# A change to a kernel

A Trainium2 kernel in raw Bass. Each change is traced through the code before it is run; then its result is given, and at the end why.

## The inputs

From the reference program:

~~~python
D_MODEL = 1024
BATCH = 1
SEQ = 256
DEPTH = 1
EPS = 1e-6
HG_HEADS = 8
HG_KDIM = 128
HG_VDIM = 128
HG_CHUNK = 64
HG_WIDTH_K = HG_HEADS * HG_KDIM
HG_WIDTH_V = HG_HEADS * HG_VDIM
MLA_HEADS = 8
MLA_Q_RANK = 384
MLA_KV_RANK = 256
MLA_NOPE = 128
MLA_ROPE = 64
MLA_VDIM = 128
MLA_QK_DIM = MLA_NOPE + MLA_ROPE
ROPE_THETA = 10000.0
Q_BLOCK = 128
N_BRANCH = 2
IN_SPLITS = (HG_WIDTH_K, HG_WIDTH_K, HG_WIDTH_V, HG_WIDTH_V, MLA_Q_RANK, MLA_KV_RANK, MLA_ROPE, D_MODEL, D_MODEL)
IN_COLS = sum(IN_SPLITS)
N_GROUPS = 8
EXPERTS_PER_GROUP = 8
N_EXPERTS = N_GROUPS * EXPERTS_PER_GROUP
TOP_K_IN_GROUP = 2
EXPERT_FF = 512
MOE_BLOCK = 128
HEAD_DIM = 64
MOBA_HEADS = 8
MOBA_BLOCK = 256
MOBA_TOPK = 3
MOBA_Q_CHUNK = 8
DSA_HEADS = 8
DSA_TOPK = 256
DSA_Q_CHUNK = 16
IDX_HEADS = 8
IDX_DIM = 64
MEM_LEN = 256
X_HEADS = 4
X_HEAD_DIM = 128
RMS_EPS = 1e-6
N_BRANCH_2 = 3
MOBA_W = MOBA_HEADS * HEAD_DIM
DSA_W = DSA_HEADS * HEAD_DIM
X_W = X_HEADS * X_HEAD_DIM
NEG_INF = -jnp.inf
def setup_inputs(seed=0):
    out = dict(first_inputs(seed))
    for name, value in second_inputs(seed + 1).items():
        if name != "x":
            out[name + "_2"] = value
    return out
def setup_inputs(seed=0):
    import zlib
    import numpy as np
    out = dict(_drawn_inputs(seed))
    spreads = {}
    factors = {'hg_out_norm_w': 3.606,
     'mla_q_norm_w': 8.0,
     'mla_kv_norm_w': 6.854,
     'router_group_b': 3.869,
     'router_expert_b': 8.0,
     'g_in_2': 5.936,
     'b_merge_2': 8.0,
     'g_mem_2': 8.0}
    for name, (base, spread) in spreads.items():
        noise = np.random.default_rng([zlib.crc32(name.encode()), seed]).standard_normal(out[name].shape)
        drawn = base * np.exp(spread * noise) if base else spread * noise
        out[name] = __import__('jax').numpy.asarray(drawn.astype(out[name].dtype))
    for name, factor in factors.items():
        out[name] = (out[name] * factor).astype(out[name].dtype)
    return out
~~~

## The kernel

This version passes the check below. Parts that the changes do not touch are left out, as marked.

~~~python
from contextlib import ExitStack
import numpy as np
import concourse.bass as bass
from concourse import mybir
F32 = mybir.dt.float32
F32R = mybir.dt.float32r
I32 = mybir.dt.int32
U32 = mybir.dt.uint32
ALU = mybir.AluOpType
ACT = mybir.ActivationFunctionType
AX = mybir.AxisListType
P = 128
S = 256
NT = S // P
D = 1024
KC = D // P
EPS = 1e-6
NEG = -1e30
USED = -3e38
# ... lines 20 to 25 left out
MLA_SCALE = 192 ** -0.5
NG, NE_G, FF = 8, 8, 512
NEXP = NG * NE_G
CAP = 32
EG = 4
GROUPS = NEXP // EG
SEL = 128
TOPK = 64
# ... lines 34 to 41 stand in the diff
    c = np.zeros((P, NCONST), np.float32)
    i = np.arange(P)
    row, col = i[:, None], i[None, :]
# ... lines 45 to 47 left out
    for n, b in enumerate(LEVELS):
        pair = (row // (2 * b) == col // (2 * b)) & (row % (2 * b) < b) & (col % (2 * b) >= b)
# ... lines 50 to 57 stand in the diff
    for t in range(NT):
        ang = ((i + t * P).astype(np.float32)[:, None] * inv).astype(np.float64)
# ... lines 60 to 95 left out
def plan():
    p = []
    def proj(*names):
        p.extend(("proj", n, "P") for n in names)
# ... lines 100 to 126 left out
    turn(1, 2, "wa1")
    p.append(("normal", 2, ""))
# ... lines 129 to 136 stand in the diff
    p.append(("stats", "mid", ""))
    proj("xk", "xv")
# ... lines 139 to 171 left out
USE, FULL_AT = {}, {}
# ... lines 173 to 175 left out
    for name, arg, regions in PLAN:
# ... lines 177 to 182 left out
        USE[name, arg] = use
# ... lines 184 to 190 left out
CHUNKS_G = [("w1", 0), ("w1", 1), ("w3", 0), ("w3", 1), ("w2", 0), ("w2", 1)]
NC_G = len(CHUNKS_G)
PAIRS = GROUPS // 2
def build(nc, ins, out):
    with ExitStack() as ctx:
        def sb(name, shape, dt=F32):
            return ctx.enter_context(nc.sbuf_tensor(name, shape, dt))
        def sem(name):
            return ctx.enter_context(nc.semaphore(name))
        ring = sb("ring", [P, SLOTS, SLOT])
        X = sb("X", [P, NT, D])
        consts = sb("consts_sb", [P, NCONST])
        arena = sb("arena", [P, 14 * 2048])
        small = sb("small", [P, 512])
# ... lines 205 to 211 stand in the diff
            n = int(np.prod(shape))
            ap = arena[:, a * 2048 + off:a * 2048 + off + n]
            if len(shape) == 1:
                return ap
            names = "abcd"[:len(shape)]
            kw = {names[i]: shape[i] for i in range(len(shape))}
            return ap.rearrange(f"p ({' '.join(names)}) -> p {' '.join(names)}", **kw)
        hT = area(12, KC, S)
# ... lines 220 to 231 left out
        obT, Y = area(4, KC, S), area(7, KC, S)
        xn = area(0, NT, D)
        xnf = area(0, NT, D)
        held = [area(2, EG, 2048), ring[:, 0:2, :].rearrange("p a (h n) -> p (a h) n", h=2),
                ring[:, 2:4, :].rearrange("p a (h n) -> p (a h) n", h=2), area(6, EG, 2048)]
        xs = [area(10, KC, SEL, off=1024 * i) for i in range(2)]
        gs, hid, hidT = area(11, FF), area(11, FF, off=512), area(11, 4, P, off=1024)
        selTs = area(11, S, off=1536)
        ysb = area(13, D)
        selA = area(12, NT, EG, CAP, off=1088)
        selW = area(12, NT, EG, CAP, off=1344)
        L = area(12, NT, 72)
        lrow = area(12, NT, 8, off=256)
        PAD = NEXP + EG
        M, W, pos = area(12, NT, NEXP, off=512), area(12, NT, PAD, off=640), area(12, NT, PAD, off=776)
        memT = area(1, KC, S)
        mem = area(13, NT, D)
        xm, xo = area(0, NT, D), area(5, NT, D)
# ... lines 250 to 265 left out
        ps = {"P0": ctx.enter_context(nc.psum_tensor("psP0", [P, 1024], F32)),
              "P1": ctx.enter_context(nc.psum_tensor("psP1", [P, 1024], F32)),
              "A": ctx.enter_context(nc.psum_tensor("psA", [P, 1024], F32)),
              "B": ctx.enter_context(nc.psum_tensor("psB", [P, 1024], F32))}
        ident = consts[:, C_ID:C_ID + P]
        caus = consts[:, C_CAUS:C_CAUS + P]
        eps = consts[:, C_EPS:C_EPS + 1]
        full = {r: sem(f"full_{r}") for r in ps}
        empty = {r: sem(f"empty_{r}") for r in ps}
        landed = [sem(f"landed_{i}") for i in range(SLOTS)]
        landed2 = [sem(f"landed2_{i}") for i in range(SLOTS)]
# ... lines 277 to 283 stand in the diff
        lb_diff, lb_sig = sem("lb_diff"), sem("lb_sig")
        angles, sines = sem("angles"), sem("sines")
        hg_sig, hg_ready = sem("hg_sig"), sem("hg_ready")
        o_sq, o_done = sem("o_sq"), sem("o_done")
        sm_max, sm_exp, probs = sem("sm_max"), sem("sm_exp"), sem("probs")
        roped = sem("roped")
        relus = sem("relus")
        rt_max, rt_exp, rt_mask = sem("rt_max"), sem("rt_exp"), sem("rt_mask")
        rt_max2, rt_exp2 = sem("rt_max2"), sem("rt_exp2")
        rounds_ready = sem("rounds_ready")
# ... lines 294 to 299 stand in the diff
        gate_read, hid_ready, turned, hidT_ready = sem("gate_read"), sem("hid_ready"), sem("turned"), sem("hidT_ready")
        no_rows = sem("no_rows")
        y_copied, scattered, added = sem("y_copied"), sem("scattered"), sem("added")
        o_summed, index_added = sem("o_summed"), sem("index_added")
# ... lines 304 to 310 left out
        def wait_full(e, key, region=None):
            for r, n in USE[key].items():
                if region in (None, r):
                    e.wait_ge(full[r], n)
        def wait_empty(e, key, region=None):
            for r, n in USE[key].items():
                if region in (None, r):
                    e.wait_ge(empty[r], n)
        def region_of(key):
            return list(USE[key])[0]
        def may_fill(e, key, region=None):
            for r, n in USE[key].items():
                if region in (None, r) and n > 1:
                    e.wait_ge(empty[r], n - 1)
        def bc(ap, shape, axis):
            return ap.unsqueeze(axis).broadcast_to(shape)
# ... lines 327 to 330 left out
        def unit_ap(name):
            slot, _, _, (_, _, _, cols, kc) = unit_at[name]
            return ring[:, slot, 0:kc * cols].rearrange("p (k n) -> p k n", k=kc)
        def wait_unit(e, name):
            e.wait_ge(unit_at[name][1], unit_at[name][2])
# ... lines 336 to 341 left out
        def moe_tensor(pe):
            zG, zU = ps["P0"][:, 0:512], ps["P0"][:, 512:1024]
            zY, zA, zH, zS = ps["P1"], ps["A"], ps["B"][:, 0:512], ps["B"][:, 512:768]
            def gather():
                for k in range(KC):
# ... lines 347 to 353 stand in the diff
                wait_chunk(pair, c)
                for k in range(4):
                    for j in range(EG):
                        mm = pe.matmul(z[j * CAP:(j + 1) * CAP, :], x[:, 4 * half + k, j * CAP:(j + 1) * CAP],
# ... lines 358 to 360 left out
            def down(pair, c, half):
# ... lines 362 to 369 left out
                mm.then_inc(used, 1)
            def scatter(parts):
                for n in parts:
# ... lines 373 to 386 stand in the diff
                    pair = pe.snap(r * PAIRS + q)
# ... lines 388 to 396 stand in the diff
                        up(pair, c + 1, zG, xs[u], 1)
                        pe.wait_ge(hid_ready, it + 1)
                        up(pair, c + 2, zU, xs[u], 0)
                        pe.wait_ge(added, it * 4 + 2)
# ... lines 401 to 405 left out
                        pe.wait_ge(selW_ready, it + 1)
                        for t in range(NT):
                            mm = pe.transpose(zS[:, t * P:(t + 1) * P], selW[:, t].rearrange("p j c -> p (j c)"), ident)
# ... lines 409 to 421 stand in the diff
            pe.wait_ge(added, last * 4 + 2)
            scatter((2, 3))
            return rounds
        def moe_scalar(act):
# ... lines 426 to 428 left out
            with act.Fori(0, rounds) as r:
                with act.Fori(0, GROUPS) as g:
# ... lines 431 to 438 left out
                    act.wait_ge(used, it * NC_G + 6)
                    act.wait_ge(scattered, it * 4 + 4)
                    act.activation(ysb, ps["P1"][:, :], ACT.Copy).then_inc(y_copied, 1)
# ... lines 442 to 481 stand in the diff
            link(tt(small[:, 218:220], small[:, 216:218], e2, ALU.mult))
            for t in range(NT):
                link(dve.tensor_scalar(one0[:, t, :], one0[:, t, :], small[:, 216 + t:217 + t], None, ALU.mult))
                link(dve.scalar_tensor_tensor(out=one1[:, t, :], in0=one1[:, t, :], scalar=small[:, 218 + t:219 + t],
# ... lines 486 to 525 stand in the diff
                        it = dve.snap((r * PAIRS + q) * 2 + u)
                        first = q * (2 * EG) + u * EG
                        add(it, 0, 1)
                        dve.wait_ge(sel_ready, it + 1)
                        w4 = W[:, :, bass.ds(first, EG)].unsqueeze(3).broadcast_to([P, NT, EG, CAP])
# ... lines 531 to 542 stand in the diff
            return rounds
        @block.sync
        def _(sp):
# ... lines 546 to 558 left out
            for n in range(len(UNITS_1)):
                if n == 2:
                    sp.dma_start(consts[:, C_CAUS:], ins["consts"][:, C_CAUS:]).then_inc(masks_in, 16)
                if UNITS_1[n][0] == "wb0":
                    wait_full(sp, ("cnorm", 0))
# ... lines 564 to 587 stand in the diff
            sp.wait_ge(rounds_ready, 1)
            rounds = sp.value_load(ints[0:1, 2:3], min_val=0, max_val=S // CAP - 1) + 1
# ... lines 590 to 593 left out
            for n in range(len(UNITS_2)):
                if n < SLOTS:
                    sp.wait_ge(used, rounds * (GROUPS * NC_G) - (2 if n < 2 else 1))
                if UNITS_2[n][0] == "um":
# ... lines 598 to 604 stand in the diff
        def _(pool):
            pool.wait_ge(rounds_ready, 1)
# ... lines 607 to 609 left out
        def _(pe):
            def transposes(key, src_of, region, n, done=True):
                may_fill(pe, key, region)
                for i in range(n):
                    mm = pe.transpose(ps[region][:, i * P:(i + 1) * P], src_of(i), ident)
                mm.then_inc(full[region], 1)
            def proj(key, name, lhs_of, rhs_of, kc, outs):
                may_fill(pe, key)
                r = region_of(key)
                for o in range(len(outs(ps[r]))):
                    dst = outs(ps[r])[o]
                    for k in range(kc):
                        mm = pe.matmul(dst, lhs_of(o, k), rhs_of(o, k), start=(k == 0), stop=(k == kc - 1))
                mm.then_inc(full[r], 1)
# ... lines 624 to 631 left out
            def token_major(key, name, src, kc=8, w=None, cols=512):
                w = unit_ap(name) if w is None else w
                proj(key, name, lambda o, k: src[:, k, o * P:(o + 1) * P],
                     lambda o, k: w[:, k], kc, rows_out(cols))
            rope_n = {"iq": 1, "ik": 1, "dq": 2, "dk": 3, "mq": 4, "mk": 5}
            for name, arg, _ in PLAN:
                key = (name, arg)
# ... lines 639 to 654 stand in the diff
                        feature_major(key, arg, hT)
# ... lines 656 to 676 left out
                    elif arg in ("wb0", "wb1"):
# ... lines 678 to 691 stand in the diff
                        token_major(key, arg, hT)
# ... lines 693 to 851 left out
        def _(act):
            n_seq = [0]
            def link(i):
                n_seq[0] += 1
                i.then_inc(act_seq, 1)
                act.wait_ge(act_seq, n_seq[0])
# ... lines 858 to 860 left out
            def square_sums(src, junk, n, col, width):
                for t in range(NT):
                    i = act.activation(junk(t), src(t), ACT.Square, accum_out=small[:, col + t:col + t + 1])
                    if t == NT - 1:
                        link(i)
                act.activation(small[:, col + 2:col + 4], small[:, col:col + 2], ACT.Sqrt, bias=eps,
                               scale=1.0 / width).then_inc(roots, 1)
            def evac_copy(key, dst, region=None, view=None, func=ACT.Copy, **kw):
                r = region or region_of(key)
                act.wait_ge(full[r], USE[key][r])
                act.activation(dst, view(ps[r]), func, **kw).then_inc(empty[r], 1)
            four = lambda z: z[:, :].rearrange("p (c n) -> p c n", c=4)
            rows = lambda z: z[:, :].rearrange("p (t n) -> p t n", t=2)
            for name, arg, _ in PLAN:
                key = (name, arg)
                if name == "norm":
                    if arg == "x":
                        act.wait_ge(consts_in, 16)
                        act.wait_ge(x_in, 32)
# ... lines 880 to 893 stand in the diff
                    act.wait_ge(stream_scaled, 1)
                    square_sums(lambda t: X[:, t, :], lambda t: xm[:, t, :], 3, 32, D)
# ... lines 896 to 985 left out
                elif name == "soft":
# ... lines 987 to 992 left out
                    for i in range(nh):
                        x = act.activation(sbuf[:, i * nk:(i + 1) * nk], sbuf[:, i * nk:(i + 1) * nk], ACT.Exp,
                                           bias=nmax[:, i:i + 1], accum_out=sums[:, i:i + 1])
                    x.then_inc(sm_exp, 1)
                elif name == "probsT":
                    g = arg
                    if SEQ[g] >= 2:
                        wait_full(act, ("pv", AT[SEQ[g] - 2]))
# ... lines 1001 to 1013 stand in the diff
                    wait_empty(act, ("proj", "w20"))
                    wait_empty(act, ("proj", "w21"))
                    square_sums(lambda t: X[:, t, :], lambda t: xo[:, t, :], 4, 48, D)
        @block.vector
        def _(dve):
            n_seq = [0]
            def link(i):
                n_seq[0] += 1
                i.then_inc(dve_seq, 1)
                dve.wait_ge(dve_seq, n_seq[0])
            def tt(o, a, b, op):
                return dve.tensor_tensor(o, a, b, op)
            n_roots = [0]
            def inverse_root(col, n=2):
                n_roots[0] += 1
                dve.wait_ge(roots, n_roots[0])
                link(dve.reciprocal(small[:, col:col + n], small[:, col:col + n]))
            four = lambda z: z[:, :].rearrange("p (c n) -> p c n", c=4)
            rows = lambda z: z[:, :].rearrange("p (t n) -> p t n", t=2)
            def into_T(key, dst, wcol):
                for t, r in enumerate("AB"):
                    dve.wait_ge(full[r], USE[key][r])
                    tt(dst[:, :, t * P:(t + 1) * P], ps[r][:, :].rearrange("p (k n) -> p k n", k=KC),
                       bc(vec[:, wcol:wcol + KC], [P, KC, P], 2), ALU.mult).then_inc(empty[r], 1)
# ... lines 1038 to 1069 left out
            for name, arg, _ in PLAN:
                key = (name, arg)
                if name == "norm" and arg == "x":
# ... lines 1073 to 1102 left out
                    dve.tensor_scalar(rope1[:, 0:2, 32:64], turn.rearrange("p (t i) -> p t i", t=2), top, -top, ALU.min, ALU.max)
                    dve.tensor_scalar(rope1[:, 2:4, 32:64], ang.rearrange("p (t i) -> p t i", t=2), top, -top,
# ... lines 1105 to 1118 stand in the diff
                        i = dve.tensor_scalar(mem[:, t, :], mem[:, t, :], small[:, 18 + t:19 + t], None, ALU.mult)
                    i.then_inc(normed, 1)
# ... lines 1121 to 1136 left out
                elif name == "proj":
# ... lines 1138 to 1162 left out
                    elif arg in ("wa0", "wa1"):
                        i = int(arg[2])
                        wait_full(dve, key)
                        tt(Y[:, 4 * i:4 * i + 4, :], four(ps[r]), GA[:, 4 * i:4 * i + 4, :], ALU.mult).then_inc(empty[r], 1)
                    elif arg in ("wb0", "wb1"):
                        i = int(arg[2])
# ... lines 1169 to 1184 stand in the diff
                        z = rows(ps[r])
                        dve.tensor_scalar(iw[:, :, :], z[:, :, 64:72], 8 ** -0.5, None, ALU.mult)
                        link(rope(z[:, :, 0:64], 1, ikr[:, :, 0:64], ikr[:, :, 64:128], cos2, sin2, (r, USE[key][r])))
# ... lines 1188 to 1219 left out
                        dve.tensor_copy(hattn[:, 2, :, :], ps["A"][:, :].rearrange("p (h n) -> p h n", h=HH)).then_inc(empty["A"], 1)
# ... lines 1221 to 1332 left out
                elif name == "pv":
# ... lines 1334 to 1345 left out
                    else:
                        gate = sg["dg" if kind == "dsa" else "mg"]
                        wait_empty(dve, ("proj", "dg" if kind == "dsa" else "mg"))
# ... lines 1349 to 1354 stand in the diff
                    rounds = experts(dve, link, tt)
                elif name == "final":
                    wait_empty(dve, ("proj", "w20"))
                    wait_empty(dve, ("proj", "w21"))
                    inverse_root(50)
                    dve.wait_ge(row_in, 32)
                    for t in range(NT):
# ... lines 1362 to 1369 stand in the diff
        if tensor != "router":
            w = np.asarray(inputs[tensor])[0][:, c0:c0 + cols]
            given[f"u_{name}"] = np.ascontiguousarray(w.reshape(kc, P, cols).transpose(1, 0, 2)).reshape(P, kc * cols)
    columns = np.zeros((P, 200), np.float32)
# ... lines 1374 to 1380 stand in the diff
    put(V_LB0, inputs["hg_lower_bound"][0], 8)
# ... lines 1382 to 1386 left out
    columns[:, 136:200] = np.asarray(inputs["router_expert_b"])[0]
# ... lines 1388 to 1393 stand in the diff
    from concourse.bass_utils import run_bass_kernel_spmd
    nc = bacc.Bacc("TRN2", target_bir_lowering=False, num_devices=1)
    arrays, ins = {}, {}
    for name, a in laid_out(inputs).items():
        arrays[f"in_{name}"] = a
        ins[name] = nc.dram_tensor(f"in_{name}", a.shape, mybir.dt.from_np(a.dtype), kind="ExternalInput").ap()
# ... lines 1400 to 1403 left out
~~~

## The check

Each version is built for the chip and then run in the instruction-level simulator with its race detector on. The run must end, and the outputs must be finite and agree with the reference within bounds. A version can fail by a data race, a semaphore race, a deadlock, NaN or inf, wrong values, a read of memory that it has not written, or a refusal by the build. The simulator fills memory that was never written with NaN and refuses most reads of bytes that still belong to an earlier tile.

## Change 1, to the kernel above

~~~diff
--- before.py
+++ after.py
@@ -34,8 +34,8 @@
 LEVELS = [1, 2, 4, 8, 16, 32, 64]
 C_ID, C_EPS, C_CAUS, C_LEV = 0, 128, 136, 264
 C_TRI = C_LEV + 128 * (len(LEVELS) + 1)
-C_ONE, C_IOTA, C_IOTA8, C_INVF, C_COS, C_SIN = (C_TRI + x for x in (128, 256, 288, 296, 328, 392))
-NCONST = C_SIN + 64
+C_ONE, C_IOTA, C_IOTA8, C_INVF, C_COS, C_SIN, C_REV8 = (C_TRI + x for x in (128, 256, 288, 296, 328, 392, 456))
+NCONST = C_REV8 + 8
 V_ATT, V_FFN, V_IN2, V_MEM, V_HGN, V_LB0, V_LB1, V_LB, V_OML, V_QN, V_KVN, V_BM = (
     0, 8, 16, 24, 32, 40, 48, 56, 64, 72, 75, 80)
 def shape_constants():
@@ -50,8 +50,9 @@
         c[:, C_LEV + P * (n + 1):C_LEV + P * (n + 2)] = pair
     c[:, C_TRI:C_TRI + P] = row < col
     c[:, C_ONE:C_ONE + P] = 1.0
-    c[:, C_IOTA:C_IOTA + CAP] = np.arange(CAP)
+    c[:, C_IOTA:C_IOTA + CAP] = np.arange(CAP) + 1
     c[:, C_IOTA8:C_IOTA8 + 8] = np.arange(8)
+    c[:, C_REV8:C_REV8 + 8] = 8 - np.arange(8)
     half = 32
     inv = (10000.0 ** (-np.arange(half, dtype=np.float64) / half)).astype(np.float32)
     c[:, C_INVF:C_INVF + half] = inv
@@ -129,8 +130,11 @@
     p.append(("norm", "mem", "AB"))
     p.extend([("probsT", 2, "B"), ("pv", 2, "B")])
     proj("wb0", "wb1")
-    proj("wo0", "wo1")
-    p.append(("norm", "ffn", "AB"))
+    proj("wo0")
+    p.append(("xT", 0, "AB"))
+    proj("wo1")
+    p.append(("xT", 1, "A"))
+    p.append(("xT", 2, "B"))
     proj("rt")
     p.append(("rank", 0, "A"))
     p.append(("moe", 0, ""))
@@ -205,7 +209,7 @@
         columns = sb("columns_sb", [P, 200])
         vec, rbias = columns[:, 0:128], columns[:, 128:200]
         rope1 = sb("rope1", [P, 4, 64])
-        rtw = sb("rtw", [P, KC, 72])
+        rtw = sb("rtw", [P, KC, 72])[:, :, :]
         idx8 = sb("idx8", [P, 8], U32)
         ints = sb("ints", [P, 4], I32)
         def area(a, *shape, off=0):
@@ -277,7 +281,7 @@
         x_in, consts_in, vec_in, mem_in = sem("x_in"), sem("consts_in"), sem("vec_in"), sem("mem_in")
         masks_in = sem("masks_in")
         pos_in = sem("pos_in")
-        row_in = sem("row_in")
+        row_in, x_sum = sem("row_in"), sem("x_sum")
         dve_seq, act_seq = sem("dve_seq"), sem("act_seq")
         squares, roots = sem("squares"), sem("roots")
         normed = sem("normed")
@@ -294,6 +298,7 @@
         chunk_in = [sem(f"chunk_in_{i}") for i in range(4)]
         used = sem("used")
         rt_in = sem("rt_in")
+        rt_scaled, wo_half, ffn_sums, tokens_ready = sem("rt_scaled"), sem("wo_half"), sem("ffn_sums"), sem("tokens_ready")
         sel_ready, pos_step = sem("sel_ready"), sem("pos_step")
         selW_ready, selT_full, selT_copied = sem("selW_ready"), sem("selT_full"), sem("selT_copied")
         gathered, xs_ready = sem("gathered"), sem("xs_ready")
@@ -347,7 +352,8 @@
                     for t in range(NT):
                         mm = pe.matmul(zA[:, k * P:(k + 1) * P], xnf[:, t, k * P:(k + 1) * P],
                                        selA[:, t].rearrange("p j c -> p (j c)"), start=(t == 0), stop=(t == NT - 1))
-                mm.then_inc(gathered, 1)
+                    if k % 4 == 3:
+                        mm.then_inc(gathered, 1)
             def wait_chunk(pair, c):
                 pe.wait_ge(chunk_in[c % 4], pair * 48 + 16 * (c // 4 + 1))
             def up(pair, c, z, x, half):
@@ -373,14 +379,13 @@
                     t, half, c = SCATTER[n]
                     pe.matmul(zA[:, c:c + 512], selTs[:, t * P:(t + 1) * P],
                               ysb[:, half * 512:(half + 1) * 512], start=True, stop=True).then_inc(scattered, 1)
+            wait_empty(pe, ("proj", "rt"))
+            pe.wait_ge(tokens_ready, 1)
+            pe.wait_ge(sel_ready, 1)
             wait_empty(pe, ("rank", 0))
-            wait_empty(pe, ("norm", "ffn"))
-            wait_empty(pe, ("proj", "wo1"))
-            wait_empty(pe, ("proj", "rt"))
+            gather()
             pe.wait_ge(rounds_ready, 1)
             rounds = pe.value_load(ints[0:1, 2:3], min_val=0, max_val=S // CAP - 1) + 1
-            pe.wait_ge(sel_ready, 1)
-            gather()
             pe.wait_ge(no_rows, 1)
             with pe.Fori(0, rounds) as r:
                 with pe.Fori(0, PAIRS) as q:
@@ -388,9 +393,10 @@
                     for u in range(2):
                         it = pe.snap(pair * 2 + u)
                         c = NC_G * u
-                        pe.wait_ge(xs_ready, it + 1)
+                        pe.wait_ge(xs_ready, it * 2 + 1)
                         pe.wait_ge(gate_read, it + 1)
                         up(pair, c, zG, xs[u], 0)
+                        pe.wait_ge(xs_ready, it * 2 + 2)
                         pe.wait_ge(y_copied, it + 1)
                         pe.wait_ge(selT_copied, it + 1)
                         scatter((0, 1))
@@ -409,13 +415,13 @@
                         mm.then_inc(selT_full, 1)
                         pe.wait_ge(hid_ready, it + 2)
                         for f in range(4):
-                            mm = pe.transpose(zH[:, f * P:(f + 1) * P], hid[:, f::4], ident)
+                            mm = pe.transpose(zH[:, f * P:(f + 1) * P], hid[:, f * P:(f + 1) * P], ident)
                         mm.then_inc(turned, 1)
                         pe.wait_ge(hidT_ready, it + 1)
                         down(pair, c + 4, 0)
                         down(pair, c + 5, 1)
             last = pe.snap(rounds * GROUPS)
-            pe.wait_ge(xs_ready, last + 1)
+            pe.wait_ge(xs_ready, last * 2 + 2)
             pe.wait_ge(y_copied, last + 1)
             pe.wait_ge(selT_copied, last + 1)
             scatter((0, 1))
@@ -442,40 +448,51 @@
             return rounds
         def route(dve, link, tt):
             iota8 = consts[:, C_IOTA8:C_IOTA8 + 8]
-            wait_empty(dve, ("proj", "rt"))
+            rev8 = consts[:, C_REV8:C_REV8 + 8]
             oneG, one0, one1 = (area(12, NT, 8, off=o) for o in (320, 336, 352))
             esel = area(12, NT, 8, off=368)
-            m8 = area(12, NT, 8, off=384)
-            m8b = area(12, NT, 8, off=400)
-            fidx = area(12, NT, off=416)
-            prod = area(12, 64, off=1024)
-            def first_of(row, top, t):
-                link(dve.max(top, row))
-                link(dve.max_index(idx8[:, :], top, row))
-                link(dve.tensor_copy(fidx[:, t:t + 1], idx8[:, 0:1]))
-            for t in range(NT):
-                first_of(L[:, t, 0:8], m8[:, t, :], t)
-                link(dve.tensor_scalar(oneG[:, t, :], iota8, fidx[:, t:t + 1], None, ALU.is_equal))
-            dve.tensor_scalar(small[:, 208:210].unsqueeze(2), m8[:, :, 0:1], -1.0, None, ALU.mult).then_inc(rt_max, 1)
-            for t in range(NT):
-                p3 = prod.rearrange("p (e g) -> p e g", g=8)
-                link(tt(p3, L[:, t, 8:72].rearrange("p (g e) -> p e g", g=8), bc(oneG[:, t, :], [P, 8, 8], 1), ALU.mult))
-                link(dve.tensor_reduce(esel[:, t, :], p3, AX.X, ALU.add))
-                first_of(esel[:, t, :], m8[:, t, :], t)
-                link(dve.tensor_scalar(one0[:, t, :], iota8, fidx[:, t:t + 1], None, ALU.is_equal))
-                link(dve.scalar_tensor_tensor(out=esel[:, t, :], in0=one0[:, t, :], scalar=USED, in1=esel[:, t, :],
-                                              op0=ALU.mult, op1=ALU.add))
-                first_of(esel[:, t, :], m8b[:, t, :], t)
-                link(dve.tensor_scalar(one1[:, t, :], iota8, fidx[:, t:t + 1], None, ALU.is_equal))
-            tt(small[:, 212:214].unsqueeze(2), m8b[:, :, 0:1], m8[:, :, 0:1], ALU.subtract).then_inc(rt_max2, 1)
-            link(tt(esel[:, :, :], one0[:, :, :], one1[:, :, :], ALU.add))
-            for t in range(NT):
-                i = tt(M[:, t, :].rearrange("p (g e) -> p g e", g=8), bc(oneG[:, t, :], [P, 8, 8], 2),
-                       bc(esel[:, t, :], [P, 8, 8], 1), ALU.mult)
-            i.then_inc(rt_mask, 1)
+            place = area(12, NT, 8, off=384)
+            rest = area(12, NT, 8, off=400)
+            prod = area(12, NT, 8, 8, off=1600)
+            rev2 = bc(rev8, [P, NT, 8], 1)
+            first = small[:, 222:224]
+            def first_of(row, top, one):
+                link(dve.tensor_reduce(top, row, AX.X, ALU.max))
+                for t in range(NT):
+                    x = dve.scalar_tensor_tensor(out=place[:, t, :], in0=row[:, t, :], scalar=top[:, t:t + 1], in1=rev8,
+                                                 op0=ALU.is_equal, op1=ALU.mult)
+                link(x)
+                link(dve.tensor_reduce(first, place, AX.X, ALU.max))
+                link(tt(one, rev2, bc(first, [P, NT, 8], 2), ALU.is_equal))
+            top_g, top_0, top_1 = small[:, 208:210], small[:, 212:214], small[:, 214:216]
+            first_of(L[:, :, 0:8], top_g, oneG)
+            link(tt(prod, L[:, :, 8:72].rearrange("p t (g e) -> p t e g", g=8), bc(oneG, [P, NT, 8, 8], 2), ALU.mult))
+            link(dve.tensor_reduce(esel, prod, AX.X, ALU.add))
+            first_of(esel, top_0, one0)
+            link(dve.scalar_tensor_tensor(out=rest, in0=one0, scalar=USED, in1=esel, op0=ALU.mult, op1=ALU.add))
+            first_of(rest, top_1, one1)
+            link(tt(esel, one0, one1, ALU.add))
+            tt(M.rearrange("p t (g e) -> p t g e", g=8), bc(oneG, [P, NT, 8, 8], 3), bc(esel, [P, NT, 8, 8], 2),
+               ALU.mult).then_inc(rt_mask, 1)
+            dve.tensor_scalar(small[:, 206:208], top_g, -1.0, None, ALU.mult).then_inc(rt_max, 1)
+            tt(small[:, 216:218], top_1, top_0, ALU.subtract).then_inc(rt_max2, 1)
+            wait_full(dve, ("rank", 0))
+            z = ps["A"]
+            p3 = pos[:, :, 0:NEXP]
+            link(dve.scalar_tensor_tensor(out=p3, in0=z[:, 0:128].rearrange("p (t e) -> p t e", t=NT), scalar=1.0, in1=M,
+                                          op0=ALU.add, op1=ALU.mult))
+            select(dve, tt, slice(0, EG))
+            link(dve.tensor_reduce(small[:, 220:221], z[:, 128:192], AX.X, ALU.max))
+            dve.memset(small[:, 222:223], 0.0).then_inc(empty["A"], 1)
+            link(dve.tensor_scalar(small[:, 220:221], small[:, 220:221], -float(CAP), None, ALU.add))
+            link(dve.tensor_scalar(small[:, 224:232], iota8, float(CAP), small[:, 220:221], ALU.mult, ALU.is_lt))
+            link(dve.tensor_reduce(small[:, 221:222], small[:, 224:232], AX.X, ALU.add))
+            dve.tensor_copy(ints[:, 2:3], small[:, 221:222]).then_inc(rounds_ready, 1)
+        def weigh(dve, link, tt):
+            oneG, one0, one1 = (area(12, NT, 8, off=o) for o in (320, 336, 352))
             dve.wait_ge(rt_exp, 1)
             dve.wait_ge(rt_exp2, 1)
-            gw, e2 = small[:, 210:212], small[:, 214:216]
+            gw, e2 = small[:, 210:212], small[:, 218:220]
             link(dve.tensor_scalar(small[:, 216:218], e2, 1.0, None, ALU.add))
             link(tt(small[:, 216:218], small[:, 216:218], gw, ALU.mult))
             link(dve.reciprocal(small[:, 216:218], small[:, 216:218]))
@@ -486,40 +503,29 @@
                                               in1=one0[:, t, :], op0=ALU.mult, op1=ALU.add))
                 link(tt(W[:, t, 0:NEXP].rearrange("p (g e) -> p g e", g=8), bc(oneG[:, t, :], [P, 8, 8], 2),
                         bc(one1[:, t, :], [P, 8, 8], 1), ALU.mult))
-            wait_full(dve, ("rank", 0))
-            z = ps["A"]
             link(dve.tensor_copy(W[:, :, NEXP:PAD], W[:, :, 0:EG]))
-            p3 = pos[:, :, 0:NEXP]
-            link(dve.tensor_scalar(p3, z[:, 0:128].rearrange("p (t e) -> p t e", t=NT), 1.0, None, ALU.add))
-            link(tt(p3, p3, M, ALU.mult))
-            link(dve.tensor_scalar(p3, p3, -1.0, None, ALU.add))
             link(dve.tensor_scalar(pos[:, :, NEXP:PAD], pos[:, :, 0:EG], -float(CAP), None, ALU.add))
-            link(dve.tensor_reduce(small[:, 220:221], z[:, 128:192], AX.X, ALU.max))
-            link(dve.tensor_scalar(small[:, 220:221], small[:, 220:221], -float(CAP), None, ALU.add))
-            link(dve.tensor_scalar(small[:, 224:232], iota8, float(CAP), small[:, 220:221], ALU.mult, ALU.is_lt))
-            link(dve.tensor_reduce(small[:, 221:222], small[:, 224:232], AX.X, ALU.add))
-            dve.tensor_copy(ints[:, 2:3], small[:, 221:222]).then_inc(rounds_ready, 1)
+        def select(dve, tt, columns):
+            iota = consts[:, C_IOTA:C_IOTA + CAP].unsqueeze(1).unsqueeze(1).broadcast_to([P, NT, EG, CAP])
+            p4 = pos[:, :, columns].unsqueeze(3).broadcast_to([P, NT, EG, CAP])
+            tt(selA, iota, p4, ALU.is_equal).then_inc(sel_ready, 1)
+        def experts(dve, link, tt):
             dve.wait_ge(rounds_ready, 1)
-            dve.memset(small[:, 222:223], 0.0).then_inc(empty["A"], 1)
-        def experts(dve, link, tt):
-            iota = consts[:, C_IOTA:C_IOTA + CAP].unsqueeze(1).unsqueeze(1).broadcast_to([P, NT, EG, CAP])
             rounds = dve.value_load(ints[0:1, 2:3], min_val=0, max_val=S // CAP - 1) + 1
             one_up(dve, "dve")
-            def select(columns):
-                p4 = pos[:, :, columns].unsqueeze(3).broadcast_to([P, NT, EG, CAP])
-                tt(selA, iota, p4, ALU.is_equal).then_inc(sel_ready, 1)
-            def rows(n, x):
-                dve.wait_ge(gathered, n)
-                tt(x, ps["A"][:, :].rearrange("p (k n) -> p k n", k=KC),
-                   bc(vec[:, V_FFN:V_FFN + KC], [P, KC, SEL], 2), ALU.mult).then_inc(xs_ready, 1)
+            def rows(it, x):
+                for h in range(2):
+                    dve.wait_ge(gathered, it * 2 + (h + 1))
+                    tt(x[:, 4 * h:4 * h + 4, :], ps["A"][:, 512 * h:512 * h + 512].rearrange("p (k n) -> p k n", k=4),
+                       bc(vec[:, V_FFN + 4 * h:V_FFN + 4 * h + 4], [P, 4, SEL], 2), ALU.mult).then_inc(xs_ready, 1)
             def add(it, *parts):
                 for n in parts:
                     t, half, c = SCATTER[n]
                     dve.wait_ge(scattered, it * 4 + (n + 1))
                     dst = X[:, t, half * 512:(half + 1) * 512]
                     tt(dst, dst, ps["A"][:, c:c + 512], ALU.add).then_inc(added, 1)
-            select(slice(0, EG))
-            rows(1, xs[0])
+            rows(0, xs[0])
+            weigh(dve, link, tt)
             with dve.Fori(0, rounds) as r:
                 with dve.Fori(0, PAIRS) as q:
                     for u in range(2):
@@ -531,12 +537,12 @@
                         tt(selW, selA, w4, ALU.mult).then_inc(selW_ready, 1)
                         dve.wait_ge(selW_ready, it + 1)
                         dve.wait_ge(pos_step, r + 1)
-                        select(bass.ds(first + EG, EG))
+                        select(dve, tt, bass.ds(first + EG, EG))
                         add(it, 2, 3)
                         dve.wait_ge(used, it * NC_G + 4)
                         dve.wait_ge(gate_read, it + 2)
                         tt(hid, gs, ps["P0"][:, 512:1024], ALU.mult).then_inc(hid_ready, 1)
-                        rows(it + 2, xs[1 - u])
+                        rows(it + 1, xs[1 - u])
                 dve.wait_ge(sel_ready, r * GROUPS + (GROUPS + 1))
                 dve.tensor_scalar(pos, pos, -float(CAP), None, ALU.add).then_inc(pos_step, 1)
             add(dve.snap(rounds * GROUPS), 0, 1, 2, 3)
@@ -564,24 +570,19 @@
                     sp.wait_ge(roped, 1)
                     sp.dma_start(mem[:, :, :], ins["mem_2"][0].rearrange("(t p) d -> p t d", p=P)).then_inc(mem_in, 16)
                 load(UNITS_1, n)
-            sp.dma_start(rtw[:, :, 0:8], ins["router_group_w"][0].rearrange("(p k) n -> p k n", k=KC)).then_inc(rt_in, 16)
-            sp.dma_start(rtw[:, :, 8:72], ins["router_expert_w"][0].rearrange("(p k) n -> p k n", k=KC)).then_inc(rt_in, 16)
+            sp.dma_start(rtw[:, :, 0:8], ins["router_group_w"][0].rearrange("(k p) n -> p k n", p=P)).then_inc(rt_in, 16)
+            sp.dma_start(rtw[:, :, 8:72], ins["router_expert_w"][0].rearrange("(k p) n -> p k n", p=P)).then_inc(rt_in, 16)
             wait_full(sp, ("proj", "wb1"))
             sp.dma_start(wrow, ins["final_norm_w"].unsqueeze(0).broadcast_to([P, D])).then_inc(row_in, 16)
-            ew = {"w1": ins["expert_w1"][0].rearrange("e (p k) n -> p e (k n)", k=KC),
-                  "w3": ins["expert_w3"][0].rearrange("e (p k) n -> p e (k n)", k=KC),
-                  "w2": ins["expert_w2"][0].rearrange("e (p k) n -> p e (k n)", k=4)}
             before_chunk = [("proj", "wb1"), ("proj", "wo0"), ("proj", "wo1"), ("proj", "wo1")]
             def pair_loads(r, q, peeled):
                 for c in range(2 * NC_G):
-                    which, half = CHUNKS_G[c % NC_G]
-                    first = EG * (c // NC_G)
                     if peeled and c < 4:
                         wait_full(sp, before_chunk[c])
                     else:
                         sp.wait_ge(used, r * (GROUPS * NC_G) + q * (2 * NC_G) + (c - 3))
-                    experts_of = slice(first, first + EG) if peeled else bass.ds(q * (2 * EG) + first, EG)
-                    sp.dma_start(held[c % 4], ew[which][:, experts_of, half * 2048:(half + 1) * 2048]).then_inc(chunk_in[c % 4], 16)
+                    src = ins["experts"][c] if peeled else ins["experts"][bass.ds(q * (2 * NC_G) + c, 1)].rearrange("a p n -> p (a n)")
+                    sp.dma_start(held[c % 4].rearrange("p e n -> p (e n)"), src).then_inc(chunk_in[c % 4], 16)
             pair_loads(0, 0, True)
             with sp.Fori(1, PAIRS) as q:
                 pair_loads(0, q, False)
@@ -598,7 +599,7 @@
                     sp.wait_ge(index_added, 6)
                     sp.dma_start(wrow_f, ins["g_final_2"].unsqueeze(0).broadcast_to([P, D])).then_inc(row_in, 16)
                 load(UNITS_2, n)
-            sp.wait_ge(normed, 6)
+            sp.wait_ge(normed, 5)
             sp.dma_start(out[0].rearrange("(t p) d -> p t d", p=P), xo[:, :, :]).then_inc(stored, 16)
             sp.wait_ge(stored, 16)
         @block.gpsimd
@@ -639,16 +640,53 @@
                 if name == "norm":
                     if arg == "x":
                         pe.wait_ge(consts_in, 16)
-                    pe.wait_ge(normed, {"x": 1, "mem": 3, "ffn": 4, "mid": 5}[arg])
-                    src = {"x": xn, "ffn": xnf, "mem": mem, "mid": xm}[arg]
+                    pe.wait_ge(normed, {"x": 1, "mem": 3, "mid": 4}[arg])
+                    src = {"x": xn, "mem": mem, "mid": xm}[arg]
                     for t, r in enumerate("AB"):
                         transposes(key, lambda i, t=t: src[:, t, i * P:(i + 1) * P], r, KC)
+                elif name == "xT":
+                    pass
+                elif name == "proj" and arg == "wo1":
+                    wait_unit(pe, arg)
+                    w, z = unit_ap(arg), ps[region_of(key)]
+                    may_fill(pe, key)
+                    for k in range(KC):
+                        mm = pe.matmul(z[:, 0:512], Y[:, k, 0:P], w[:, k], start=(k == 0), stop=(k == KC - 1))
+                    mm.then_inc(wo_half, 1)
+                    wait_empty(pe, ("proj", "wo0"))
+                    for t, r in enumerate("AB"):
+                        transposes(("xT", 0), lambda i, t=t: X[:, t, i * P:(i + 1) * P], r, 4)
+                    for k in range(KC):
+                        mm = pe.matmul(z[:, 512:1024], Y[:, k, P:S], w[:, k], start=(k == 0), stop=(k == KC - 1))
+                        if k == 3:
+                            pe.wait_ge(x_sum, 1)
+                            may_fill(pe, ("xT", 1), "A")
+                            for i in range(4, KC):
+                                tr = pe.transpose(ps["A"][:, i * P:(i + 1) * P], X[:, 0, i * P:(i + 1) * P], ident)
+                            tr.then_inc(full["A"], 1)
+                    mm.then_inc(full[region_of(key)], 1)
+                elif name == "proj" and arg == "rt":
+                    pe.wait_ge(rt_scaled, 1)
+                    may_fill(pe, key)
+                    z = ps[region_of(key)]
+                    def logits(t):
+                        for k in range(KC):
+                            mm = pe.matmul(z[:, t * 512:t * 512 + 72], hT[:, k, t * P:(t + 1) * P], rtw[:, k],
+                                           start=(k == 0), stop=(k == KC - 1))
+                        return mm
+                    wait_empty(pe, ("xT", 0))
+                    wait_empty(pe, ("xT", 1))
+                    logits(0)
+                    wait_empty(pe, ("proj", "wo1"))
+                    may_fill(pe, ("xT", 2), "B")
+                    for i in range(4, KC):
+                        tr = pe.transpose(ps["B"][:, i * P:(i + 1) * P], X[:, 1, i * P:(i + 1) * P], ident)
+                    tr.then_inc(full["B"], 1)
+                    wait_empty(pe, ("xT", 2))
+                    logits(1).then_inc(full[region_of(key)], 1)
                 elif name == "proj":
                     unit = STEP_UNIT.get(arg, arg)
-                    if unit == "rt":
-                        pe.wait_ge(rt_in, 32)
-                    else:
-                        wait_unit(pe, unit)
+                    wait_unit(pe, unit)
                     if arg == "hf0":
                         wait_empty(pe, ("norm", "x"))
                     if arg in ("hf0", "hf1", "hq0", "hq1", "ga0", "ga1", "gb0", "gb1"):
@@ -678,14 +716,10 @@
                         if arg == "wb0":
                             wait_empty(pe, ("pv", 2))
                         feature_major(key, arg, obT)
-                    elif arg in ("wo0", "wo1"):
-                        if arg == "wo0":
-                            wait_empty(pe, ("proj", "wb0"))
-                            wait_empty(pe, ("proj", "wb1"))
+                    elif arg == "wo0":
+                        wait_empty(pe, ("proj", "wb0"))
+                        wait_empty(pe, ("proj", "wb1"))
                         token_major(key, arg, Y)
-                    elif arg == "rt":
-                        wait_empty(pe, ("norm", "ffn"))
-                        token_major(key, arg, hT, w=rtw, cols=72)
                     elif arg in ("iq", "dq", "dk", "dv", "mq", "mk", "mv"):
                         if arg == "iq":
                             wait_empty(pe, ("norm", "mid"))
@@ -880,14 +914,30 @@
                         square_sums(lambda t: X[:, t, :], lambda t: xn[:, t, :], 0, 0, D)
                         act.wait_ge(lb_diff, 1)
                         act.activation(vec[:, V_LB:V_LB + 8], vec[:, V_LB:V_LB + 8], ACT.Sigmoid).then_inc(lb_sig, 1)
-                    elif arg == "ffn":
-                        wait_empty(act, ("proj", "wo0"))
-                        wait_empty(act, ("proj", "wo1"))
-                        square_sums(lambda t: X[:, t, :], lambda t: xnf[:, t, :], 1, 8, D)
                     elif arg == "mem":
                         act.wait_ge(mem_in, 16)
                         wait_full(act, ("scores", 2))
                         square_sums(lambda t: mem[:, t, :], lambda t: memT[:, :, :].rearrange("p k s -> p (k s)")[:, t * D:(t + 1) * D], 2, 16, D)
+                elif name == "xT":
+                    if arg == 0:
+                        act.activation(small[:, 236:237], eps, ACT.Sqrt)
+                        wait_empty(act, ("proj", "wo0"))
+                        for t in range(NT):
+                            act.activation(xnf[:, t, 0:512], X[:, t, 0:512], ACT.Square, accum_out=small[:, 228 + t:229 + t])
+                        for t, r in enumerate("AB"):
+                            act.wait_ge(full[r], USE[key][r])
+                            act.activation(hT[:, 0:4, t * P:(t + 1) * P], ps[r][:, 0:512].rearrange("p (k n) -> p k n", k=4),
+                                           ACT.Copy).then_inc(empty[r], 1)
+                    elif arg == 1:
+                        act.wait_ge(x_sum, 1)
+                        act.activation(xnf[:, 0, 512:D], X[:, 0, 512:D], ACT.Square, accum_out=small[:, 230:231])
+                        evac_copy(key, hT[:, 4:KC, 0:P], region="A", view=lambda z: z[:, 512:1024].rearrange("p (k n) -> p k n", k=4))
+                    else:
+                        wait_empty(act, ("proj", "wo1"))
+                        act.activation(xnf[:, 1, 512:D], X[:, 1, 512:D], ACT.Square,
+                                       accum_out=small[:, 231:232]).then_inc(squares, 1)
+                        act.wait_ge(ffn_sums, 1)
+                        act.activation(small[:, 10:12], small[:, 232:234], ACT.Sqrt, bias=eps, scale=1.0 / D).then_inc(roots, 1)
                 elif name == "stats":
                     act.wait_ge(added, rounds * (4 * GROUPS) + 4)
                     square_sums(lambda t: X[:, t, :], lambda t: xm[:, t, :], 3, 24, D)
@@ -1001,13 +1051,17 @@
                     evac_copy(key, (prT_1 if g < 3 else prT_2)[:, SEQ[g] % 2],
                               view=lambda z: z[:, :].rearrange("p (b n) -> p b n", b=8))
                 elif name == "rank":
+                    act.wait_ge(ffn_sums, 2)
+                    for t in range(NT):
+                        x = act.activation(xnf[:, t, :], X[:, t, :], ACT.Copy, scale=small[:, 10 + t:11 + t])
+                    x.then_inc(tokens_ready, 1)
                     act.wait_ge(rt_max, 1)
                     for t in range(NT):
-                        x = act.activation(lrow[:, t, :], L[:, t, 0:8], ACT.Exp, bias=small[:, 208 + t:209 + t],
+                        x = act.activation(lrow[:, t, :], L[:, t, 0:8], ACT.Exp, bias=small[:, 206 + t:207 + t],
                                            accum_out=small[:, 210 + t:211 + t])
                     x.then_inc(rt_exp, 1)
                     act.wait_ge(rt_max2, 1)
-                    act.activation(small[:, 214:216], small[:, 212:214], ACT.Exp).then_inc(rt_exp2, 1)
+                    act.activation(small[:, 218:220], small[:, 216:218], ACT.Exp).then_inc(rt_exp2, 1)
                 elif name == "moe":
                     rounds = moe_scalar(act)
                 elif name == "final":
@@ -1105,14 +1159,6 @@
                                       ALU.min, ALU.max).then_inc(angles, 1)
                     dve.wait_ge(lb_sig, 1)
                     link(dve.tensor_scalar(vec[:, V_OML:V_OML + 8], vec[:, V_LB:V_LB + 8], -1.0, 1.0, ALU.mult, ALU.add))
-                elif name == "norm" and arg == "ffn":
-                    inverse_root(10)
-                    for t in range(NT):
-                        i = dve.tensor_scalar(xnf[:, t, :].rearrange("p (k q) -> p k q", k=KC),
-                                              X[:, t, :].rearrange("p (q k) -> p k q", k=KC),
-                                              small[:, 10 + t:11 + t], None, ALU.mult)
-                    i.then_inc(normed, 1)
-                    into_T(key, hT, V_FFN)
                 elif name == "norm" and arg == "mem":
                     inverse_root(18)
                     for t in range(NT):
@@ -1169,16 +1215,21 @@
                         wait_full(dve, key)
                         link(tt(GB[:, 4 * i:4 * i + 4, :], four(ps[r]), GB[:, 4 * i:4 * i + 4, :], ALU.mult))
                         tt(Y[:, 4 * i:4 * i + 4, :], Y[:, 4 * i:4 * i + 4, :], GB[:, 4 * i:4 * i + 4, :], ALU.add).then_inc(empty[r], 1)
-                    elif arg in ("wo0", "wo1", "w20", "w21"):
+                    elif arg == "wo1":
+                        dve.wait_ge(wo_half, 1)
+                        tt(X[:, 0, 512:D], ps[r][:, 0:512], X[:, 0, 512:D], ALU.add).then_inc(x_sum, 1)
+                        wait_full(dve, key)
+                        tt(X[:, 1, 512:D], ps[r][:, 512:1024], X[:, 1, 512:D], ALU.add).then_inc(empty[r], 1)
+                    elif arg in ("wo0", "w20", "w21"):
                         i = int(arg[2])
                         wait_full(dve, key)
                         x = tt(X[:, :, 512 * i:512 * i + 512], rows(ps[r]), X[:, :, 512 * i:512 * i + 512], ALU.add)
                         x.then_inc(empty[r], 1)
                     elif arg == "rt":
                         wait_full(dve, key)
-                        dve.wait_ge(vec_in, 16)
                         for t in range(NT):
-                            x = tt(L[:, t, :], ps[r][:, t * 512:t * 512 + 72], rbias[:, :], ALU.add)
+                            x = dve.scalar_tensor_tensor(out=L[:, t, :], in0=ps[r][:, t * 512:t * 512 + 72], scalar=small[:, 10 + t:11 + t],
+                                                         in1=rbias, op0=ALU.mult, op1=ALU.add)
                         x.then_inc(empty[r], 1)
                     elif arg == "ikw":
                         wait_full(dve, key)
@@ -1349,6 +1400,19 @@
                         c0, n = h0 // 2, nh // 2
                         tt(gate[:, c0:c0 + n, tsl], ps["B"][:, 0:n * P].rearrange("p (h n) -> p h n", h=n),
                            gate[:, c0:c0 + n, tsl], ALU.mult).then_inc(empty["B"], 1)
+                elif name == "xT":
+                    if arg == 0:
+                        dve.wait_ge(rt_in, 32)
+                        tt(rtw, rtw, bc(vec[:, V_FFN:V_FFN + KC], [P, KC, 72], 2), ALU.mult).then_inc(rt_scaled, 1)
+                    elif arg == 2:
+                        wait_full(dve, key)
+                        dve.tensor_copy(hT[:, 4:KC, P:S], ps["B"][:, 512:1024].rearrange("p (k n) -> p k n", k=4)).then_inc(empty["B"], 1)
+                        dve.wait_ge(squares, 1)
+                        tt(small[:, 232:234], small[:, 228:230], small[:, 230:232], ALU.add).then_inc(ffn_sums, 1)
+                        n_roots[0] += 1
+                        dve.wait_ge(roots, n_roots[0])
+                        dve.reciprocal(small[:, 10:12], small[:, 10:12]).then_inc(ffn_sums, 1)
+                        dve.wait_ge(ffn_sums, 2)
                 elif name == "rank":
                     route(dve, link, tt)
                 elif name == "moe":
@@ -1362,8 +1426,7 @@
                         i = dve.scalar_tensor_tensor(out=xo[:, t, :], in0=X[:, t, :], scalar=small[:, 50 + t:51 + t],
                                                      in1=wrow_f, op0=ALU.mult, op1=ALU.mult)
                     i.then_inc(normed, 1)
-_AS_THEY_ARE = ["x", "mem_2", "router_group_w", "router_expert_w", "expert_w1", "expert_w3", "expert_w2", "final_norm_w",
-                "g_final_2"]
+_AS_THEY_ARE = ["x", "mem_2", "router_group_w", "router_expert_w", "final_norm_w", "g_final_2"]
 def laid_out(inputs):
     given = {name: np.ascontiguousarray(inputs[name]) for name in _AS_THEY_ARE}
     for name, tensor, c0, cols, kc in UNITS_1 + UNITS_2:
@@ -1374,7 +1437,7 @@
     def put(at, v, k):
         columns[:, at:at + k] = np.asarray(v).reshape(k, P).T
     put(V_ATT, inputs["attn_norm_w"][0], 8)
-    columns[:, V_FFN:V_FFN + 8] = np.asarray(inputs["ffn_norm_w"])[0].reshape(P, 8)
+    put(V_FFN, inputs["ffn_norm_w"][0], 8)
     put(V_IN2, inputs["g_in_2"][0], 8)
     put(V_MEM, inputs["g_mem_2"][0], 8)
     put(V_HGN, inputs["hg_out_norm_w"][0], 1)
@@ -1388,6 +1451,13 @@
     given["columns"] = columns
     given["places"] = np.ascontiguousarray(np.asarray(inputs["positions"])[0].reshape(NT, P).T)
     given["consts"] = shape_constants()
+    stream = np.empty((GROUPS, NC_G, P, EG, 2048), np.float32)
+    for c, (which, half) in enumerate(CHUNKS_G):
+        w = np.asarray(inputs[f"expert_{which}"])[0]
+        rows = 2 if which == "w2" else 4
+        w = w.reshape(GROUPS, EG, 2 * rows, P, -1)[:, :, half * rows:(half + 1) * rows]
+        stream[:, c] = w.transpose(0, 3, 1, 2, 4).reshape(GROUPS, P, EG, 2048)
+    given["experts"] = stream.reshape(GROUPS * NC_G, P, EG * 2048)
     return given
 def kernel(**inputs):
     import concourse.bacc as bacc
~~~

### Trace

1. Hunks in order.
- `C_REV8` and `NCONST` grow by 8 columns; `C_IOTA` becomes 1..32, and `C_REV8` holds 8..1.
- The plan replaces `norm ffn` by `xT` 0 (AB), 1 (A) and 2 (B).
- `rtw` becomes an AP. New semaphores: `x_sum`, `rt_scaled`, `wo_half`, `ffn_sums`, `tokens_ready`.
- `gather` signals twice; the PE prologue is reordered; `xs_ready` counts double; `hid` is sliced contiguously.
- `route` is rewritten and split into `route` and `weigh`, and `select` moves out of `experts`; `rows` works in halves of psA.
- SP: new router layout, expert stream, `normed` 5.
- PE: `wo1` and `rt` get their own bodies. ACT: `xT`, and `rank` makes the tokens. DVE: `wo1`, `rt`, `xT`.
- Host: V_FFN and the expert layout.

2. Do the region counters stay consistent? Call psA's count at `xT` 0 a, and psB's b. Then `xT` 1 is a+1 and `rank` a+2; `xT` 2 is b+1. PE raises full A and full B once in the `xT` 0 transposes, full A once at `tr.then_inc(full["A"], 1)`, and full B once in `rt`. ACT gives empty A and B for `xT` 0 and empty A through `evac_copy` for `xT` 1. DVE gives empty B for `xT` 2, and empty A for `rank` at the memset. Every use has one increment each way, in plan order.

3. Can the engines wait in a ring? PE finishes the first `wo1` half and raises `wo_half`, then waits for `wo0` empty, which DVE gives earlier in its plan. DVE's `xT` 0 waits for `rt_in` 32; SP issues those loads after the UNITS_1 loads and before `wait_full(sp, ("proj", "wb1"))`. The load helper's slot wait is left out. DVE then adds token half 0, giving `x_sum` 1, which PE needs at k=3 along with ACT's empty A for `xT` 0. PE finishes, DVE adds the other half, and empty for `wo1` follows. PE does `logits(0)` after `xT` 1, transposes into psB, and waits for DVE's copy. ACT, DVE, ACT, DVE pass through `squares`, `ffn_sums` 1, `roots`, `ffn_sums` 2. No cycle appears.

4. Do the X accesses race? PE transposes X columns 0..511 after `wo0` empty; DVE meanwhile writes only 512..1023. Token 0's upper half is read after `x_sum`, token 1's after `wo1` empty. ACT's squares carry the same waits: `wo0` empty, `x_sum`, `wo1` empty. Ordered.

5. PSUM banks. While DVE reads `ps[r][:,0:512]`, PE writes columns 512:1024 of that tensor, the other 2 KiB bank. The transposes inside the accumulation go to psA, whose clear of the written bits cannot touch the `wo1` bank: the Trainium skill's PSUM page limits that clear to the output's bank. PE fills psA's and psB's upper banks only after `may_fill` confirms ACT's reads are done. During gather, k=0..3 lie in psA's bank 0 and k=4..7 in bank 1; DVE reads bank 0 after the first signal. Disjoint.

6. hT and the scratch in area 12. `logits(0)` reads k=0..7 of token block 0, after `xT` 0 and `xT` 1 are emptied. `logits(1)` needs block 1: k=0..3 from ACT's psB copy, k=4..7 from DVE, awaited by `wait_empty(pe, ("xT", 2))`. L overwrites hT at 0..144 only after the full signal of the second logits. `prod` is 2·8·8 = 128 floats at 1600..1728, beyond selW's end, 1344+256 = 1600. No overlap.

7. RMS. Columns 228,229 are lower-half sums and 230,231 upper; the add pairs them by token. `squares` is awaited at 1; printed code raises it only in `xT` 2, though left-out lines could raise it too. DVE waits for `ffn_sums` 2 before using small 10:12, and so does ACT before `tokens_ready`. Is junk in xnf overwritten safely? The `squares` to `ffn_sums` chain finishes the junk writes first. The logits equal r·(X·g·W)+bias, since scaling by token commutes with the matmul.

8. Routing values. `place` is (row == top)·(8−i), whose maximum picks the first maximum; `one` marks it. `prod` is [P,2,e,g], with oneG broadcast over e and the sum over g, so esel is the chosen group's row. `rest` adds −3e38 at the winner, finite. The ACT inputs are −top_g in 206:208 and top_1−top_0 in 216:218, read before `weigh` rewrites 216:218 after `rt_exp2`. e2 in 218:220 is updated in place at equal addresses. Operands have at most three free dimensions, as `selA` has, and each DVE op has at most one PSUM input.

9. Positions. p3 = (rank+1)·M gives 0 for unchosen tokens, and iota now starts at 1, so zero never matches. The wrap columns are pos−32 and each round subtracts 32; a chosen rank 32 has pos 33, then 1. Consistent.

10. Counts. `rows(0)` waits for `gathered` 1, 2 and raises `xs_ready` 1, 2; PE at it=0 waits for 1 and 2. For it=5, `rows(5)` needs 11 and 12, raises 11 and 12, and PE waits for 11 and 12. At the end, last·2+2 equals two per call over last+1 calls. The scatter into psA follows the second wait, so psA is read. `up(...,0)` uses only x[0:4], covered by the first. The gather inside the loop stands in left-out lines with its own waits.

11. Is selA overwritten under a gather? The first `select` is in `route`; the next follows `rows`, which waited for both gather signals. W and the wrap columns are linked in `weigh` before the loop. `weigh` waits for `rt_exp`, which ACT raises after the tokens without needing `weigh`. The early gather waits for `tokens_ready`, `sel_ready` 1 and `rank` empty, and that memset follows the linked read of psA.

12. The expert stream. Chunk g·6+c with g=2q+u is 12q+6u+c, the index used. w1 is cut into k blocks of 128 rows, four per half; w2 into two per half of 1024. That agrees with x[4·half+k] and with contiguous `hid` blocks. V_FFN by `put` and rtw by `(k p)` match. Size: EG·2048 floats on both sides. The view `a p n -> p (a n)` has a of size 1; whether the builder merges it is not shown, but it is a trivial group.

13. Removed waits. `normed` loses one increment: `mid` waits for 4, the store for 5. `vec_in` in `rt` goes, but DVE has read `vec` since the start of its plan. MoE's waits on `norm ffn` and `wo1` are covered by PE's own in `rt`. `ACT.Copy` with a per-partition scale is a legal ACTIVATE operand as far as the ScalarE page goes: it lists a [128,1] pointer scale for any function.

14. Weighing: no fault closes on the printed lines. The riskiest new access is PE reading hT for the logits, written by two engines; `wait_empty(pe, ("xT", 2))` and the two before it close it. Residual risk lies in left-out lines, in `squares`, and in rearrange handling. The forecast is a pass.

Verdict before the run: it passes the check (chance of passing: 80 in 100).

### Result

The version failed with a data race.

~~~text
RaceCondition: Single-core race (core 0)
READ(arena) without proper synchronization with prior op WRITE(arena) which is DVE instruction #174, but this READ is only synchronized with DVE instructions through #173.
Prior Instruction I-3587 : DVE TensorScalarPtr wait:S[full_P0]>=15 out=[dt.float32@arena_set+24576:[[28672, 128], [1, 72]]] in=[dt.float32@psP0_set:[[1024, 128], [1, 72]], dt.float32@small_set+10:[[512, 128], [1, 1]], dt.float32@columns_sb_set+128:[[200, 128], [1, 72]]] op0=AluOpType.mult reverse0=False op1=AluOpType.add reverse1=False apply_transpose=False is_tensor_scalar_addr=False is_scalar_tensor_tensor=True is_tensor_tensor_scan=False negate_second_output=False 
Current Instruction I-3589 : DVE TensorReduce out=[dt.float32@small_set+208:[[512, 128], [1, 2]]] in=[dt.float32@arena_set+24576:[[28672, 128], [72, 2], [1, 8]]] op=AluOpType.max axis=AxisListType.X  update:S[dve_seq]++1
~~~

## Trying a fix

The write I-3587 is the `rt` branch's first `scalar_tensor_tensor`, for t = 0: arena offset 24576 is 12·2048, where `L` starts, with 72 columns from psP0 and `small` column 10 as the scalar. The read I-3589 is the first `tensor_reduce` of `first_of(L[:, :, 0:8], top_g, oneG)`, into `small` column 208. DVE is synchronized only through #173, while the write is #174. The second token's write raises `empty[r]`, but DVE does not wait for it: the change removed `wait_empty(dve, ("proj", "rt"))` from `route`, and program order alone does not order the read. A repair must wait for both writes before the first read. Restoring that line in `route` does so with the existing increment, and covers the later reads of `L`. The printed reads of `M`, `pos` and `esel` have links or semaphore chains.

~~~diff
--- before.py
+++ after.py
@@ -450,4 +450,5 @@
             iota8 = consts[:, C_IOTA8:C_IOTA8 + 8]
             rev8 = consts[:, C_REV8:C_REV8 + 8]
+            wait_empty(dve, ("proj", "rt"))
             oneG, one0, one1 = (area(12, NT, 8, off=o) for o in (320, 336, 352))
             esel = area(12, NT, 8, off=368)
~~~

The wait needs psP0's empty count 15, raised by the second `L` write, so both tokens' logits are complete before the `tensor_reduce`. The increment is issued by DVE before the wait and depends on nothing later, so no count changes and no deadlock arises. The remaining risk is a second fault hidden by this early stop, in the new gather halves, the expert stream or left-out lines; the printed chains recount cleanly. Chance of passing: 84 in 100.

The patched version passed the check.

The run confirms that the restored `wait_empty(dve, ("proj", "rt"))` cures the fault; the patched version was not run on a chip. Of the change it gives up only the deletion of that wait; the end of the `rt` branch could hold the wait too. One claim is partly a guess: for "The printed reads of `M`", the chain from `rt_mask` to the full signal of `rank` runs through left-out PE lines.

## Why change 1 failed

The Trainium skill's VectorE page says that the automatic DRAIN after every DVE op does not make a same-engine read-after-write safe; for the race detector, which decided here, the pair needs a wait or an explicit drain. Before the change, the wait at the head of `route` protected both writes. On the chip the outcome is unclear: one intervening DVE op removes the staleness measured there, and `t=0` has one. The `t=1` write has none, but the reduce reads its first 8 of 72 columns, while the stale part measured there for a `tensor_copy` was in the writer's last columns, about 32 in bf16.

The trace in hindsight. Step 13 went wrong. It set out to list the removed waits but left out `wait_empty(dve, ("proj", "rt"))`, the line deleted from the head of `route`; step 1 reduced that hunk to "`route` is rewritten". Step 6 checked that `L` is written only after the logits have been read from `hT`, and step 8 checked the arithmetic of `first_of`. Neither asked what orders DVE's own write of `L` before DVE's own read, so queue order was silently taken as completion.

The printed code showed it: the two `rt` writes have no `link`, the plan places `rank` directly after `proj rt`, and the new `route` issues its reduce before any wait. Inside the new `route`, nearly every other dependent DVE pair is ordered by `link`. Step 14 inherited the gap: its statement that no fault closes on the printed lines, and its forecast of a pass, are false.

To carry over. When a rewrite deletes a wait on an engine's own signal, look for the same-engine write it was guarding. A wait on a region being emptied can also be the only order between one Vector instruction's output and the next one's input.
